# A change to a kernel

A Trainium2 kernel in raw Bass. Each change is traced through the code before it is run; then its result is given, and at the end why.

## The inputs

From the reference program:

~~~python
D_MODEL = 1024
BATCH = 1
SEQ = 1024
DEPTH = 1
DEC_BATCH = 1
DEC_SEQ = 32
PAST_LEN = 512
CHUNK = 64
D_PLE = 256
D_MIX = D_MODEL
D_A = D_MIX // 4
H_A = 4
GMLP_CHUNK = 128
D_B = D_MIX // 4
CONV_W = 3
D_C = D_MIX // 2
H_C = 4
DV_C = D_C // H_C
DK_C = DV_C // 2
GATE_RANK = 16
GATE_TAU = 16.0
D_FF = 2816
EPS = 1e-6
SPLIT_SIZES = (D_A, D_A, D_B, D_B, D_B, H_C * DK_C, H_C * DK_C, D_C, D_C, GATE_RANK)
P_TOT = sum(SPLIT_SIZES)
SPLIT_IDX = tuple(int(s) for s in np.cumsum(SPLIT_SIZES)[:-1])
kernel_name = "hybrid_streaming_gmlp_conv_gla_step"
_drawn_inputs = setup_inputs
def setup_inputs(seed: int = 0) -> dict:
    key = jax.random.key(seed)
    ks = jax.random.split(key, 32)
    def nrm(k, shape, scale=1.0):
        return jax.random.normal(k, shape, jnp.float32) * scale
    def gain(k, shape):
        return 1.0 + 0.05 * jax.random.normal(k, shape, jnp.float32)
    return {
        "x_prompt": nrm(ks[0], (BATCH, SEQ, D_MODEL)),
        "x_sample": nrm(ks[1], (DEC_BATCH, DEC_SEQ, D_MODEL)),
        "p_prompt": nrm(ks[2], (DEPTH, BATCH, SEQ, D_PLE)),
        "p_sample": nrm(ks[3], (DEPTH, DEC_BATCH, DEC_SEQ, D_PLE)),
        "state_conv": nrm(ks[4], (DEPTH, DEC_BATCH, CONV_W - 1, D_B)),
        "state_gla": nrm(ks[5], (DEPTH, DEC_BATCH, H_C, DK_C, DV_C), 0.5),
        "norm_ffn1": gain(ks[6], (DEPTH, D_MODEL)),
        "w_ffn1_gate": nrm(ks[7], (DEPTH, D_MODEL, D_FF), D_MODEL ** -0.5),
        "w_ffn1_up": nrm(ks[8], (DEPTH, D_MODEL, D_FF), D_MODEL ** -0.5),
        "w_ffn1_down": nrm(ks[9], (DEPTH, D_FF, D_MODEL), D_FF ** -0.5),
        "norm_mix": gain(ks[10], (DEPTH, D_MODEL)),
        "w_in": nrm(ks[11], (DEPTH, D_MODEL, P_TOT), D_MODEL ** -0.5),
        "w_s": nrm(ks[12], (DEPTH, H_A, GMLP_CHUNK, GMLP_CHUNK), GMLP_CHUNK ** -0.5),
        "b_s": 1.0 + 0.01 * jax.random.normal(ks[13], (DEPTH, H_A, GMLP_CHUNK), jnp.float32),
        "conv_w": nrm(ks[14], (DEPTH, CONV_W, D_B), CONV_W ** -0.5),
        "w_gate2": nrm(ks[15], (DEPTH, GATE_RANK, H_C * DK_C), GATE_RANK ** -0.5),
        "b_gate2": nrm(ks[16], (DEPTH, H_C * DK_C), 0.1),
        "gla_norm": gain(ks[17], (DEPTH, D_C)),
        "w_o": nrm(ks[18], (DEPTH, D_MIX, D_MODEL), D_MIX ** -0.5),
        "norm_ffn2": gain(ks[19], (DEPTH, D_MODEL)),
        "w_ffn2_gate": nrm(ks[20], (DEPTH, D_MODEL, D_FF), D_MODEL ** -0.5),
        "w_ffn2_up": nrm(ks[21], (DEPTH, D_MODEL, D_FF), D_MODEL ** -0.5),
        "w_ffn2_down": nrm(ks[22], (DEPTH, D_FF, D_MODEL), D_FF ** -0.5),
        "norm_ple": gain(ks[23], (DEPTH, D_MODEL)),
        "w_ple_gate": nrm(ks[24], (DEPTH, D_MODEL, D_MODEL), D_MODEL ** -0.5),
        "w_ple_proj": nrm(ks[25], (DEPTH, D_PLE, D_MODEL), D_PLE ** -0.5),
        "final_norm": gain(ks[26], (D_MODEL,)),
    }
def setup_inputs(seed=0):
    import zlib
    import numpy as np
    out = dict(_drawn_inputs(seed))
    spreads = {}
    factors = {'b_s': 8.0, 'gla_norm': 3.966, 'norm_ffn2': 3.879, 'norm_ple': 8.0}
    for name, (base, spread) in spreads.items():
        noise = np.random.default_rng([zlib.crc32(name.encode()), seed]).standard_normal(out[name].shape)
        drawn = base * np.exp(spread * noise) if base else spread * noise
        out[name] = __import__('jax').numpy.asarray(drawn.astype(out[name].dtype))
    for name, factor in factors.items():
        out[name] = (out[name] * factor).astype(out[name].dtype)
    return out
~~~

## The kernel

This version passes the check below. Parts that the changes do not touch are left out, as marked.

~~~python
from contextlib import ExitStack
import concourse.bass as bass
from concourse import mybir
P = 128
F32 = mybir.dt.float32
F32R = mybir.dt.float32r
ALU = mybir.AluOpType
ACT = mybir.ActivationFunctionType
def hybrid_trunk(nc, a, o):
    (y_prompt, y_sample, conv_prompt, gla_prompt, conv_sample, gla_sample, v_sample) = o
    depth, batch, seq, d_ple = a["p_prompt"].shape
    _, dec_batch, dec, d = a["x_sample"].shape[0:1] + a["x_sample"].shape[0:1] + a["x_sample"].shape[1:]
# ... lines 13 to 15 left out
    KT = d // P
# ... lines 17 to 20 left out
    NTILE = seq // P
# ... lines 22 to 50 left out
            for _ in range(PAIRS):
                for _ in range(2):
                    take_unit(take(SET_A))
                    take_unit(take(SET_B, counted=False))
                for _ in range(2):
                    tiles = [take((SET_A, SET_B)[j % 2]) for j in range(4)]
                    take_unit(tiles[3])
        def down(self, j, pair=PAIRS - 1):
            return j % 2, (self.a, self.b)[j % 2] + STEP * pair + 2 + j // 2
    ffn1 = Ffn()
    g_gl = take(SET_A)
    u_gl = take_unit(g_gl)
    g_va = [take(SET_B), take(SET_A)]
    u_va = [take_unit(g) for g in g_va]
    g_z = [take(SET_B), take(SET_A)]
    g_qkv = [take((SET_B, SET_A)[i % 2]) for i in range(8)]
    u_qkv = [take_unit(g) for g in g_qkv]
    g_big = [take(SET_A) for _ in range(NTILE + 1)]
    u_big = [take_unit(g) for g in g_big]
    g_r = g_big[NTILE:] + [take((SET_B, SET_A)[i % 2]) for i in range(3)]
    u_r = u_big[NTILE:] + [take_unit(g) for g in g_r[1:]]
    g_wo = [take((SET_A, SET_B)[j % 2]) for j in range(KT)]
    u_wo = [take_unit(g) for g in g_wo]
    ffn2 = Ffn()
    g_gate = [take(SET_A) for _ in range(KT)]
    g_proj = [take(SET_B, counted=False) for _ in range(KT)]
# ... lines 77 to 83 stand in the diff
    NROUND = 3
    N_STATE_OUT = 9
    N_MIX_IN = GL_ROWS // rank + heads + 2
    def at_step(value, i, add=STEP):
        return value + add * i
    def used_up(n, i=0):
        if isinstance(i, int):
            n, i = n + STEP * i, 0
            return done[n - 2]
        s, count = done[n - 2 + STEP]
        return s, count - STEP + STEP * i
    ctx = ExitStack()
    with ctx:
        base = (nc.sbuf_base + 63) // 64 * 64
        top = [base]
        def at(name, shape, dt=F32, offset=None):
            n = 4
            for s in shape[1:]:
                n *= s
            if offset is None:
                offset = top[0]
                top[0] += (n + 31) // 32 * 32
            return nc.alloc_sbuf_tensor_at(name, shape, dt, offset=offset)
        x = at("x", [P, KT, T])
        late = x
        xh = at("xh", [P, KT, T], F32R)
        xl = at("xl", [P, KT, T], F32R)
        wst = [at(f"wst{b}", [P, KT, P]) for b in range(2)]
        wh = [at(f"wh{b}", [P, KT, P], F32R) for b in range(2)]
        wl = [at(f"wl{b}", [P, KT, P], F32R) for b in range(2)]
# ... lines 114 to 118 left out
        cols = at("cols", [P, 48])
# ... lines 120 to 156 left out
        decay = at("decay", [P, NPAIR, 2 * NTILE + 1])
        w2 = at("w2", [P, 2 * P])
        ln = at("ln", [P, 16])
        keep_hi = at("keep_hi", [P, P])
        keep_lo = at("keep_lo", [P, P])
        top[0] = max(top[0], ffn_end)
        assert top[0] <= nc.sbuf_usable_end, (top[0], nc.sbuf_usable_end)
        gl = mix[0:GL_ROWS, V_, :]
        gl_parts = at("gl_parts", [P, T], F32R, offset=st_a.manual_sbuf_range[0])[0:GL_ROWS]
        w2_parts = at("w2_parts", [P, 2 * P], F32R, offset=v_n.manual_sbuf_range[0])[0:GL_ROWS]
        ws_in = st_q
        reset = acc
        flat = mix[:].rearrange("p a b -> p (a b)")
        ZW = T + 4
        zp = flat[:, 0:2 * ZW].rearrange("p (c t) -> p c t", c=2)
        cacc = flat[:, 2 * ZW:3 * ZW - 2]
        diag_o = st_a[:].rearrange("p a b -> p (a b)")[:, 0:T]
        r_gate = at("r_gate", [P, T], offset=ke_n.manual_sbuf_range[0])
        osq = acc
        assert ke_n.manual_sbuf_range[0] + T * 4 <= a_t.manual_sbuf_range[1] and 3 * ZW <= 4 * T
        ps = ctx.enter_context(nc.psum_tensor("ps", [P, 8, 512], F32))
        SETS = (0, 3)
        x_dram = nc.dram_tensor("x_spill", [P, KT, T], F32).ap()
        def sem(name):
            return ctx.enter_context(nc.semaphore(name))
# ... lines 182 to 187 stand in the diff
        ones_set = sem("ones_set")
        mask_set = sem("mask_set")
        small_in = sem("small_in")
        gain_in = sem("gain_in")
        x_in = [sem(f"x_in{i}") for i in range(NTILE + 1)]
        rows_t = sem("rows_t")
        cols_set = sem("cols_set")
        xt_full = sem("xt_full")
        xt_dve = sem("xt_dve")
        xt_act = sem("xt_act")
        x_sq = sem("x_sq")
        xh_used = sem("xh_used")
        xg_hi = sem("xg_hi")
        xg_lo = sem("xg_lo")
        sq_set = sem("sq_set")
        sq_added = sem("sq_added")
        rs_cols = sem("rs_cols")
        rms_set = sem("rms_set")
        inv_set = sem("inv_set")
        diag_set = sem("diag_set")
        r_full = sem("r_full")
        r_set = sem("r_set")
        g_silu = sem("g_silu")
        g_silu_r = sem("g_silu_r")
        h_set = sem("h_set")
# ... lines 213 to 313 left out
        X_BANKS = [(3, 5, 1)[t % 3] if t < TILE_ENDS[1] else (3, 5)[t % 2] for t in range(NTILE)] + [7]
# ... lines 315 to 319 left out
        def rows_of(t):
            return slice(t * P, min(t * P + P, T))
        def rank_parts(b, m):
            return wh[b][:, :, 0:GL_ROWS].rearrange("p k (c m r) -> p k c m r", c=3, m=2)[:, :, :, m, :]
        def rank_columns(b):
            return wst[b][:, :, 0:rank].unsqueeze(2).broadcast_to([P, KT, 3, rank])
        def wait_copied(eng, n):
            by_act = sum(t < n for t in BY_ACT)
# ... lines 328 to 335 left out
        def fin_row(t):
            return slice(0, P) if t < NTILE else slice(P - dec, P)
# ... lines 338 to 341 left out
        row_of, n_rows = {}, 0
        for name, n in ROWS:
            row_of[name] = n_rows
            n_rows += n
        assert n_rows <= 48
        GAIN = [row_of[n] for n in ("norm_ffn1", "norm_mix", "norm_ffn2", "norm_ple")]
        def gain(norm, j):
            return cols[:, GAIN[norm] + j:GAIN[norm] + j + 1]
# ... lines 350 to 357 left out
        def _(sp):
            def load(n, src, i=0, dst=None):
                b = n % 2
                if not (isinstance(i, int) and n + STEP * i < 2):
                    sp.wait_ge(w_lo, at_step(n - 1, i))
                sp.dma_start(wst[b][:] if dst is None else dst, src).then_inc(w_landed[b], 16)
            def column_tile(w, cs):
                return w[0, :, cs].rearrange("(k p) n -> p k n", p=P)
            def load_pair(f, wg, wu, wd, i, loaded=0):
# ... lines 367 to 370 left out
                for half in range(2):
                    n = f.unit + 4 + half
                    src = wd[0, bass.ds(i * 2 * P, 2 * P), half * 4 * P:(half + 1) * 4 * P]
                    load(n, src.rearrange("(k p) n -> p k n", p=P), i,
                         wst[n % 2][:].rearrange("p (k q) n -> p k (q n)", k=2))
            ffn_w1 = (a["w_ffn1_gate"], a["w_ffn1_up"], a["w_ffn1_down"])
            ffn_w2 = (a["w_ffn2_gate"], a["w_ffn2_up"], a["w_ffn2_down"])
            def load_row(name, n, signal):
                v = a[name][0] if name != "state_conv" else a[name][0, 0]
                v = v.rearrange("w (c p) -> (w c) p", p=P) if len(v.shape) == 2 else \
                    v.rearrange("(c p) -> c p", p=P)
                sp.dma_start(rows[row_of[name]:row_of[name] + n, :], v).then_inc(signal, 16)
            def load_x(t):
                if t < NTILE:
                    sp.dma_start(xin[:, t, :], a["x_prompt"][0, t * P:t * P + P, :]).then_inc(x_in[t], 16)
                else:
                    sp.dma_start(xin_s[0:dec, :], a["x_sample"][0]).then_inc(x_in[t], 16)
            load_x(0)
            load_row(*ROWS[0], gain_in)
            for t in range(1, TILE_ENDS[0]):
                load_x(t)
            load(ffn1.unit, column_tile(ffn_w1[0], slice(0, P)))
            for t in range(TILE_ENDS[0], TILE_ENDS[1]):
                load_x(t)
            for name, n in ROWS[1:]:
                load_row(name, n, small_in)
            for t in range(TILE_ENDS[1], NTILE + 1):
                load_x(t)
            load(ffn1.unit + 1, column_tile(ffn_w1[1], slice(0, P)))
            load_pair(ffn1, *ffn_w1, 0, loaded=1)
            with sp.Fori(1, PAIRS) as i:
                load_pair(ffn1, *ffn_w1, i)
            load(u_gl, column_tile(a["w_in"], slice(COL_GL, COL_GL + rank)),
                 dst=wst[u_gl % 2][:, :, 0:rank])
            tiles = [COL_VA, COL_VA + 1, COL_Q, COL_Q + 1, COL_K, COL_K + 1, COL_V, COL_V + 1,
                     COL_V + 2, COL_V + 3] + [COL_B + i for i in range(6)] + [COL_U, COL_U + 1] + \
                    [COL_R + i for i in range(heads)]
            for i, c in enumerate(tiles):
                load(u_va[0] + i, column_tile(a["w_in"], slice(c * P, c * P + P)))
                if i == 0:
                    for j in range(KT):
                        s, use = ffn1.down(j)
                        sp.wait_ge(free[s], released[s][use])
                        sp.dma_start(x_dram[:, j, :], x[:, j, :]).then_inc(spilled, 16)
                if i == 1:
                    sp.wait_ge(rs_cols, 1)
                    for m in range(GL_ROWS // rank):
                        sp.dma_start(w2[m * rank:m * rank + rank, :], a["w_gate2"][0]).then_inc(mix_in, 16)
                    for h in range(heads):
                        sp.dma_start(bias[64 * (h % 2):64 * (h % 2) + 64, h // 2, :],
                                     a["b_s"][0, h:h + 1, :].broadcast_to([64, P])).then_inc(mix_in, 16)
                    for e in range(2):
                        sp.dma_start(s_in[64 * e:64 * e + 64, :, :],
                                     a["state_gla"][0, 0].rearrange("(q e) k v -> e k q v", e=2)[e]
                                     ).then_inc(mix_in, 16)
                    sp.dma_start(ws_in[:], a["w_s"][0].rearrange("h i j -> i h j")).then_inc(ws_landed, 16)
            sp.wait_ge(s0_set, NTILE)
            sp.wait_ge(s1_set, NTILE + 1)
            sp.wait_ge(va_n_set, NTILE + 1)
            for dst, s in ((gla_prompt, s0), (gla_sample, s1)):
                for e in range(2):
                    sp.dma_start(dst[0, 0].rearrange("(q e) k v -> e k q v", e=2)[e],
                                 s[64 * e:64 * e + 64, :, :]).then_inc(state_out, 16)
            sp.dma_start(v_sample[0, 0], va_n[0:dec, :]).then_inc(state_out, 16)
            sp.wait_ge(z_set, 2)
            with nc.allow_non_contiguous_dma("two columns of z a stream, 1024 numbers in all"):
                for c in range(2):
                    for dst, end in ((conv_prompt, seq + 2), (conv_sample, ZW)):
                        sp.dma_start(dst[0, 0][:, c * P:c * P + P].rearrange("w p -> p w"),
                                     zp[:, c, end - 2:end]).then_inc(state_out, 16)
            for j in range(KT):
                load(u_wo[j], column_tile(a["w_o"], slice(j * P, j * P + P)))
                if j == 0:
                    sp.wait_ge(ya_set, 2)
                    sp.wait_ge(yb_set, 2)
                    sp.wait_ge(spilled, 16 * KT)
                    sp.dma_start(x[:], x_dram).then_inc(reloaded, 16)
            load_pair(ffn2, *ffn_w2, 0)
            sp.wait_ge(y_lo, KT)
            sp.wait_ge(state_out, 16 * N_STATE_OUT)
            sp.dma_start(pnat[:, 0:NTILE, :], a["p_prompt"][0, 0].rearrange("(t p) c -> p t c", p=P)
                         ).then_inc(p_in, 16)
            sp.dma_start(pnat[0:dec, NTILE, :], a["p_sample"][0, 0]).then_inc(p_in, 16)
            sp.dma_start(wpst[:], a["w_ple_proj"][0].rearrange("(k p) n -> p k n", p=P)).then_inc(p_in, 16)
            with sp.Fori(1, PAIRS) as i:
                load_pair(ffn2, *ffn_w2, i)
            for j in range(KT):
                load(u_ple[j], column_tile(a["w_ple_gate"], slice(j * P, j * P + P)))
                if j == 0:
                    sp.wait_ge(p_copied, NROUND)
                    sp.dma_start(g_final, a["final_norm"].rearrange("(o n) -> o n", o=1)
                                 .broadcast_to([P, d])).then_inc(gf_in, 16)
            for t in range(NTILE + 1):
                sp.wait_ge(fin_set, t + 1)
                if t < NTILE:
                    sp.dma_start(y_prompt[0, t * P:t * P + P, :], y_out(t)).then_inc(outs[t % 4], 16)
                else:
                    sp.dma_start(y_sample[0], y_out(t)[P - dec:P]).then_inc(outs[t % 4], 16)
            for b in range(4):
                sp.wait_ge(outs[b], 16 * len(range(b, NTILE + 1, 4)))
            sp.wait_ge(state_out, 16 * N_STATE_OUT)
        @block.gpsimd
        def _(pool):
            def add_squares(norm):
                for j in range(1, KT):
                    pool.wait_ge(sq_set, KT * (norm - 1) + j + 1)
                    if j > 1:
                        pool.wait_ge(sq_added, (KT - 1) * (norm - 1) + j - 1)
                    pool.tensor_tensor(acc[:], acc[:], sq[:, j % 2, :], ALU.add).then_inc(sq_added, 1)
            def silu_times_r(n_silu, n_h):
                pool.wait_ge(g_silu, n_silu)
                if n_h is not None:
                    pool.wait_ge(h_set, n_h)
                pool.tensor_tensor(sr[:], sg[:], r[:], ALU.mult).then_inc(g_silu_r, 1)
            def ffn_pairs(before):
                def pair(i):
                    n = before + i
                    first = isinstance(n, int) and n == 0
                    silu_times_r(n * 2 + 1, None if first else n * (1 + NB))
                    silu_times_r(n * 2 + 2, n * (1 + NB) + 1)
                pair(0)
                with pool.Fori(1, PAIRS) as i:
                    pair(i)
            pool.memset(ones[:], 1.0).then_inc(ones_set, 1)
            pool.memset(eps[:], EPS).then_inc(ones_set, 1)
            pool.memset(ident[:], 0.0).then_inc(ones_set, 1)
            pool.wait_ge(ones_set, 3)
# ... lines 498 to 504 stand in the diff
            pool.memset(reset[:], 1.0).then_inc(reset_set, 1)
            pool.wait_ge(reset_set, 1)
            pool.memset(reset[:].rearrange("p (b n) -> p b n", n=dec)[:, 0:T // dec:L // dec, 0:1], 0.0
                        ).then_inc(reset_set, 1)
            for m, big in ((keep_hi, 3e38), (keep_lo, -3e38)):
                pool.memset(m[:], big).then_inc(mask_set, 1)
            pool.wait_ge(mask_set, 2)
            for m in (keep_hi, keep_lo):
                pool.memset(m[0:L, L:P], 0.0).then_inc(mask_set, 1)
            pool.wait_ge(mask_set, 4)
            for m in (keep_hi, keep_lo):
                pool.affine_select(out=m[:], in_=m[:], compare_op=ALU.is_ge, fill=0.0, base=0,
                                   pattern=[[1, P]], channel_multiplier=-1).then_inc(mask_set, 1)
            pool.wait_ge(ws_landed, 16)
            pool.memset(ws_in[0:L, :, L:P], 0.0).then_inc(ws_masked, 1)
            pool.memset(ke_n[:], 0.0).then_inc(zeroed, 1)
            pool.memset(s0[:], 0.0).then_inc(zeroed, 1)
            for c in range(NPAIR):
                pool.wait_ge(e_pos, c + 1)
                pool.tensor_copy(decay[:, c, 0:2 * NTILE], mix[:, Q_ + c, L - 1:seq:L])
                pool.tensor_copy(decay[:, c, 2 * NTILE:2 * NTILE + 1], mix[:, Q_ + c, T - 1:T]
                                 ).then_inc(decay_set, 1)
                pool.wait_ge(decay_set, c + 1)
                pool.tensor_tensor(mix[:, Q_ + c, :], mix[:, Q_ + c, :], r[:], ALU.mult).then_inc(e_r, 1)
                pool.wait_ge(e_neg, c + 1)
# ... lines 530 to 547 left out
            for c in range(2):
                pool.memset(zp[:, c, 0:2], 0.0)
                first = row_of["state_conv"] + c
                pool.tensor_copy(zp[:, c, seq + 2:seq + 4], cols[:, first:first + 3:2])
# ... lines 552 to 581 left out
                pool.tensor_tensor(x[:, j, :], x[:, j, :], h32[:], ALU.add).then_inc(x_added, 1)
        @block.scalar
        def _(act):
            def split_hi(n, i=0, width=P):
                b = n % 2
                act.wait_ge(w_landed[b], 16 * (n // 2 + 1 + STEP // 2 * i))
                wait_used(act, n, i)
                if width == rank:
                    act.activation(rank_parts(b, 0), rank_columns(b), ACT.Copy).then_inc(w_hi, 1)
                else:
                    act.activation(wh[b][:], wst[b][:], ACT.Copy).then_inc(w_hi, 1)
            def x_square(t):
                w = P if t < NTILE else dec
                src = xin[:, t, :] if t < NTILE else xin_s[0:dec, :]
                act.wait_ge(x_in[t], 16)
                if t > 0:
                    act.wait_ge(x_sq, t)
                act.activation(sg[0:w, 0:d], src, ACT.Square, accum_out=ss[0:w, t:t + 1]).then_inc(x_sq, 1)
            def x_hi(norm, j):
                act.activation(xh[:, j, :], x[:, j, :], ACT.Copy, scale=gain(norm, j)).then_inc(xg_hi, 1)
            def square(norm, j):
                if j == 0 and norm > 1:
                    act.wait_ge(rs_cols, norm - 1)
                if j > 2:
                    act.wait_ge(sq_added, (KT - 1) * (norm - 1) + j - 2)
                act.activation(acc[:] if j == 0 else sq[:, j % 2, :], x[:, j, :], ACT.Square
# ... lines 608 to 614 stand in the diff
                else:
                    act.wait_ge(rs_cols, norm)
                    sums_ = ps[:, 6, :]
                act.activation(rcol[:, 0:NTILE], sums_[:, 0:NTILE], ACT.Sqrt, bias=eps[:], scale=1.0 / d)
                act.activation(rcol[0:dec, NTILE:NTILE + 1], sums_[0:dec, NTILE:NTILE + 1], ACT.Sqrt,
                               bias=eps[0:dec], scale=1.0 / d).then_inc(rms_set, 1)
            def norm_copies(norm):
                act.wait_ge(r_full, 2 * norm + 1)
                act.activation(r[:, 0:seq].rearrange("p (b n) -> p b n", b=2), ps[:, 6:8, :], ACT.Copy
                               ).then_inc(r_set, 1)
                act.wait_ge(r_full, 2 * norm + 2)
                act.activation(r[:, seq:T], ps[:, 6, 0:dec], ACT.Copy).then_inc(r_set, 1)
            def silu(f, q, i, k):
                act.wait_ge(free[SET_A], at_step(released[SET_A][f.a + q], i))
                if not (isinstance(k, int) and k == 0):
                    act.wait_ge(g_silu_r, k)
                act.activation(sg[:], tg[:], ACT.Silu).then_inc(g_silu, 1)
            def h_part(n, q, cols_):
                act.wait_ge(h_set, n)
                act.activation(hh[:, q, cols_], h32[:, cols_], ACT.Copy).then_inc(h_hi, 1)
            def ffn(f, before, norm, extra=None):
                def pair(i, first=False, last=False):
                    n = f.unit
                    k = before + i
                    split_hi(n + 1, i)
# ... lines 640 to 645 left out
                    silu(f, 0, i, 2 * k)
                    if not first:
                        split_hi(n + 2, i)
                    h_part((1 + NB) * k + 1, 0, slice(0, T))
                    split_hi(n + 3, i)
                    silu(f, 1, i, 2 * k + 1)
                    split_hi(n + 4, i)
                    for blk in range(NB):
                        h_part((1 + NB) * k + 2 + blk, 1, slice(blk * TB, blk * TB + TB))
                    split_hi(n + 5, i)
                    for j in range(KT if last else 0):
                        if j == KT // 2:
                            split_hi(n + 6, i, rank if norm == 0 else P)
                        s, use = f.down(j)
                        act.wait_ge(free[s], released[s][use])
                        square(norm + 1, j)
                        x_hi(norm + 1, j)
                    if not last:
                        split_hi(n + 6, i)
                return pair
            def p_copies():
                for g in range(NROUND):
                    act.wait_ge(p_full, g + 1)
                    w = min(4 * P, T - 4 * P * g)
                    act.activation(p_t[:, :, 4 * P * g:4 * P * g + w], ps[:, 6:8, 0:w], ACT.Copy
# ... lines 671 to 677 stand in the diff
                        act.wait_ge(xt_full, t + 1)
                        act.activation(x[:, :, rows_of(t)], x_ps(t)[:, :, 0:rows_of(t).stop - t * P],
                                       ACT.Copy).then_inc(xt_act, 1)
                copied = TILE_ENDS[blk]
                if blk == 0:
                    split_hi(ffn1.unit)
                    act.wait_ge(cols_set, 1)
                wait_copied(act, copied)
# ... lines 686 to 693 stand in the diff
                pair(i)
            pair(PAIRS - 1, last=True)
            split_hi(u_va[0])
            norm_roots(1)
            split_hi(u_va[1])
            norm_copies(1)
            act.wait_ge(mix_in, 16 * N_MIX_IN)
            act.activation(w2_parts, w2[0:GL_ROWS, :], ACT.Copy).then_inc(w2_set, 1)
            act.wait_ge(free[g_gl[0]], released[g_gl[0]][g_gl[1]])
            act.activation(gl_parts, gl, ACT.Copy).then_inc(gl_set, 1)
            split_hi(u_qkv[0])
            for c in range(NPAIR):
                s, use = g_z[c]
                act.wait_ge(full[s], use + 1)
                act.activation(mix[:, KE + c, :].rearrange("p (b n) -> p b n", b=NB), banks(s), ACT.Abs,
                               bias=cols[:, row_of["b_gate2"] + c:row_of["b_gate2"] + c + 1]
                               ).then_inc(z_abs, 1)
                act.wait_ge(z_abs, c + 1)
                act.activation(mix[:, KE + c, :], mix[:, KE + c, :], ACT.Exp, scale=-1.0).then_inc(z_exp, 1)
                act.wait_ge(z_exp, c + 1)
                act.activation(mix[:, KE + c, :], mix[:, KE + c, :], ACT.Ln, bias=ones[:, 0:1]
                               ).then_inc(z_log, 1)
                if c == 0:
                    split_hi(u_qkv[1])
            split_hi(u_qkv[2])
# ... lines 719 to 727 left out
            def mixers(p, e, w=P):
# ... lines 729 to 743 left out
                act.activation(wh[n % 2][:], wst[n % 2][:], ACT.Copy).then_inc(w_hi, 1)
# ... lines 745 to 767 left out
            def conv_first(c):
# ... lines 769 to 772 left out
                act.activation(cacc, zp[:, c, 0:ZW - 2], ACT.Copy, scale=cols[:, tap:tap + 1]
# ... lines 774 to 847 left out
            def last_sigmoid(blk):
                cs = slice(blk * TB, blk * TB + TB)
# ... lines 850 to 878 left out
        def _(dve):
            def split_lo(n, i=0, width=P):
                b = n % 2
                dve.wait_ge(w_hi, at_step(n + 1, i))
                if width == rank:
                    dve.tensor_tensor(rank_parts(b, 1), rank_columns(b), rank_parts(b, 0).bitcast(F32),
                                      ALU.subtract).then_inc(w_lo, 1)
                else:
                    dve.tensor_tensor(wl[b][:], wst[b][:], wh[b][:].bitcast(F32), ALU.subtract
                                      ).then_inc(w_lo, 1)
            def x_lo(norm, j):
                dve.wait_ge(xg_hi, xg_before(norm) + j + 1)
                dve.scalar_tensor_tensor(xl[:, j, :], x[:, j, :], gain(norm, j), xh[:, j, :].bitcast(F32),
                                         ALU.mult, ALU.subtract).then_inc(xg_lo, 1)
# ... lines 893 to 906 left out
            def ffn(f, before, norm):
                def pair(i, first=False, last=False):
# ... lines 909 to 917 left out
                    def h_lo_part(m, q, cs):
                        dve.wait_ge(h_hi, nh + m)
                        dve.tensor_tensor(hl[:, q, cs], h32[:, cs], hh[:, q, cs].bitcast(F32),
                                          ALU.subtract).then_inc(h_lo, 1)
# ... lines 922 to 934 left out
                    h_lo_part(1, 0, slice(0, T))
                    scale_gate(1)
                    split_lo(n + 4, i)
                    for blk in range(NB):
                        cs = slice(blk * TB, blk * TB + TB)
# ... lines 940 to 946 left out
                                          ).then_inc(h_set, 1)
                        h_lo_part(2 + blk, 1, cs)
                    split_lo(n + 5, i)
                    for j in range(KT):
                        if j == (KT - 2 if last else KT // 2):
                            split_lo(n + 6, i, rank if last and norm == 0 else P)
                        s = j % 2
                        dve.wait_ge(full[s], at_step((f.a, f.b)[s] + 3 + j // 2, i))
                        if i is not None and not first:
                            dve.wait_ge(free[s], at_step(released[s][f.down(j, 0)[1]] - RELEASES[s], i,
                                                         RELEASES[s]))
                        dve.scalar_tensor_tensor(blocks(x[:, j, :]), banks(s), 0.5, blocks(x[:, j, :]),
                                                 ALU.mult, ALU.add).then_inc(free[s], 1)
                        if last and j > 0:
                            x_lo(norm + 1, j - 1)
                    if last:
                        x_lo(norm + 1, KT - 1)
                return pair
            copied = 0
            for blk in range(NB):
                for t in range(copied, TILE_ENDS[blk]):
                    if t not in BY_ACT:
                        dve.wait_ge(xt_full, t + 1)
                        dve.tensor_copy(x[:, :, rows_of(t)], x_ps(t)[:, :, 0:rows_of(t).stop - t * P]
                                        ).then_inc(xt_dve, 1)
# ... lines 972 to 981 stand in the diff
                    dve.wait_ge(xg_hi, KT * blk + j + 1)
                    if blk == 0 and j == 0:
# ... lines 984 to 990 stand in the diff
                pair(i)
            pair(PAIRS - 1, last=True)
            def result(use):
                s, u = use
                dve.wait_ge(full[s], u + 1)
                return banks(s)
            def keep(use, slot):
                src = result(use)
                dve.tensor_tensor(blocks(mix[:, slot, :]), src, blocks(r[:]), ALU.mult
                                  ).then_inc(free[use[0]], 1)
            split_lo(u_va[0])
            finish_norm(1)
            split_lo(u_va[1])
            dve.wait_ge(r_set, 4)
            s, use = g_gl
            dve.wait_ge(full[s], use + 1)
            dve.tensor_tensor(blocks(gl), banks(s)[0:GL_ROWS], blocks(r[0:GL_ROWS]), ALU.mult
                              ).then_inc(free[s], 1)
            dve.wait_ge(w2_set, 1)
            rows_ = slice(2 * GLW, 3 * GLW)
            dve.tensor_tensor(w2_parts[rows_], w2[rows_, :], w2_parts[rows_].bitcast(F32), ALU.subtract
                              ).then_inc(w2_low, 1)
            dve.wait_ge(gl_set, 1)
            rows_ = slice(GLW, 2 * GLW)
            dve.tensor_tensor(gl_parts[rows_], gl[rows_], gl_parts[rows_].bitcast(F32), ALU.subtract
                              ).then_inc(gl_low, 1)
            split_lo(u_qkv[0])
            def z_min(c):
                s, use = g_z[c]
                dve.wait_ge(z_abs, c + 1)
                dve.tensor_scalar(blocks(mix[:, K_ + c, :]), banks(s),
                                  cols[:, row_of["b_gate2"] + c:row_of["b_gate2"] + c + 1], 0.0,
# ... lines 1023 to 1031 left out
            for c in range(NPAIR):
# ... lines 1033 to 1035 left out
                dve.tensor_tensor(mix[:, K_ + c, :], mix[:, K_ + c, :], mix[:, KE + c, :], ALU.subtract
# ... lines 1037 to 1068 left out
            def mixers(p, e, w=P):
# ... lines 1070 to 1074 left out
                dve.wait_ge(w_hi, n + 1 + 2 * p)
                dve.tensor_tensor(wl[n % 2][:], wst[n % 2][:], wh[n % 2][:].bitcast(F32), ALU.subtract
                                  ).then_inc(w_lo, 1)
# ... lines 1078 to 1087 left out
                for m in range(nblk):
                    rs = slice(L * m, min(L * m + L, w))
# ... lines 1090 to 1097 left out
                dve.tensor_scalar(va_n[0:w, :], va, ln[0:w, 6:7], ln[0:w, 9:10], ALU.subtract, ALU.mult
# ... lines 1099 to 1159 left out
            def o_norm(h):
                g = cols[:, row_of["gla_norm"] + h:row_of["gla_norm"] + h + 1]
# ... lines 1162 to 1168 left out
            def conv(c):
                dve.wait_ge(conv_begun, c + 1)
                for m in range(1, 3):
# ... lines 1172 to 1174 left out
                    dve.scalar_tensor_tensor(cacc, zp[:, c, m:m + ZW - 2], cols[:, tap:tap + 1], cacc,
                                             ALU.mult, ALU.add).then_inc(conv_acc, 1)
            def y_part(k):
                dve.wait_ge(y_hi, k + 1)
                dve.tensor_tensor(xl[:, k, :], y_of(k), xh[:, k, :].bitcast(F32), ALU.subtract
# ... lines 1180 to 1223 left out
            dve.tensor_tensor(wpl[:], wpst[:], wph[:].bitcast(F32), ALU.subtract).then_inc(wp_lo, 1)
# ... lines 1225 to 1227 left out
            for c in range(2):
                dve.wait_ge(p_hi, c + 1)
                dve.tensor_tensor(hl[:, c, :], p_t[:, c, :], hh[:, c, :].bitcast(F32), ALU.subtract
# ... lines 1231 to 1249 left out
            def last_gate_scaled(blk):
                cs = slice(blk * TB, blk * TB + TB)
# ... lines 1252 to 1256 left out
            def last_tile_added(blk):
                cs = slice(blk * TB, blk * TB + TB)
# ... lines 1259 to 1292 left out
        def _(pe):
# ... lines 1294 to 1309 left out
            def project(n, s, i=0, ready=None, hooks={}, by_block=None, tell_used=False):
                pe.wait_ge(w_lo, at_step(n + 1, i))
                b = n % 2
                def tile(k, blks):
                    return three_passes(lambda blk: ps[:, SETS[s] + blk, 0:TB], wh[b][:, k, :],
                                        wl[b][:, k, :], xh[:, k, :], xl[:, k, :], blks, k == 0, k == KT - 1)
# ... lines 1316 to 1335 left out
                    last = pe.matmul(ps[0:w, 6, c0 + t:c0 + t + 1], column_sums[:, t * P:t * P + w], ones[:, 0:1],
                                     start=True, stop=True)
                last.then_inc(signal, 1)
            def spread(dg, signal):
                for m in range(2):
                    last = pe.matmul(ps[:, 6 + m, :], ones[:], dg[:, m * 512:m * 512 + 512],
                                     start=True, stop=True)
                last.then_inc(signal, 1)
            def spread_sample(dg, signal):
                pe.matmul(ps[:, 6, 0:dec], ones[0:dec, :], dg[0:dec, seq:T], start=True, stop=True
                          ).then_inc(signal, 1)
            def norm_sums(norm):
                sums(acc, sq_added, (KT - 1) * norm, rs_cols)
            def norm_spread(norm):
                pe.wait_ge(diag_set, norm + 1)
                spread(diag, r_full)
            def norm_spread_sample(norm):
                pe.wait_ge(r_set, 2 * norm + 1)
                spread_sample(diag, r_full)
            def ffn(f, before, norm, last_hooks={}):
                def pair(i, first=False, last=False):
                    k = before + i
                    nh = (1 + NB) * k
                    n = f.unit
                    if not (first and norm == 0):
                        wait_free(SET_A, f.a, i)
# ... lines 1362 to 1368 stand in the diff
                    wait_free(SET_A, f.a + 1, i)
                    project(n + 2, SET_A, i)
                    pe.wait_ge(h_set, nh + 1)
                    project(n + 3, SET_B, i, by_block=True)
                    for j in range(KT):
                        s = j % 2
                        if j % 4 == 0:
                            pe.wait_ge(w_lo, at_step(n + 5 + j // 4, i))
                        if j == 1:
                            pe.wait_ge(h_set, nh + 1 + NB)
                        else:
                            wait_free(s, (f.a, f.b)[s] + 2 + j // 2, i)
                        b = (n + 4 + j // 4) % 2
                        def down(q, blks):
                            m = q * 4 + j % 4
                            return three_passes(lambda blk: ps[:, SETS[s] + blk, 0:TB], wh[b][:, m, :],
                                                wl[b][:, m, :], hh[:, q, :], hl[:, q, :], blks,
                                                q == 0, q == 1)
                        if j == 0:
                            pe.wait_ge(h_lo, nh + 1)
                        last_mm = down(0, range(NB))
                        if j == 0:
                            for blk in range(NB):
                                pe.wait_ge(h_lo, nh + 2 + blk)
                                last_mm = down(1, (blk,))
                        else:
                            last_mm = down(1, range(NB))
                        last_mm.then_inc(full[s], 1)
                return pair
            def x_tile(t):
                pe.wait_ge(x_in[t], 16)
                if t == NTILE:
                    pe.wait_ge(cols_set, 2)
                earlier = [u for u in range(t) if X_BANKS[u] == X_BANKS[t]]
                if earlier:
                    wait_copied(pe, earlier[-1] + 1)
                w = P if t < NTILE else dec
                src = xin[:, t, :] if t < NTILE else xin_s[0:dec, :]
                for j in range(KT):
                    last = pe.transpose(x_ps(t)[:, j, 0:w], src[:, j * P:j * P + P], ident[0:w, 0:w])
                last.then_inc(xt_full, 1)
            def rows_as_columns(n):
                pe.transpose(ps[:, 7, 0:n], rows[0:n, :], ident[0:n, 0:n]).then_inc(rows_t, 1)
            pe.wait_ge(ones_set, 1)
            for _ in range(7):
                pe.matmul(ps[:, 7, 0:P], ones[:], ones[:], start=True, stop=True)
            pe.wait_ge(ones_set, 4)
            x_tile(0)
            pe.wait_ge(gain_in, 16)
            rows_as_columns(KT)
# ... lines 1419 to 1431 stand in the diff
                    last = three_passes(lambda blk: ps[:, blk, 0:TB], wh[0][:, k, :], wl[0][:, k, :],
                                        xh[:, k, :], xl[:, k, :], (blk,), k == 0, k == KT - 1)
            last.then_inc(full[SET_A], 1)
            wait_copied(pe, NTILE + 1)
            pair = ffn(ffn1, 0, 0)
            pair(0, first=True)
            with pe.Fori(1, PAIRS - 1) as i:
                pair(i)
            pair(PAIRS - 1, last=True)
            def project_rank(n, s):
                pe.wait_ge(w_lo, n + 1)
                for k in range(KT):
                    pe.wait_ge(xg_lo, xg_before(1) + k + 1)
                    for x_ in (xh, xl):
                        for blk in range(NB):
                            last = pe.matmul(ps[0:GL_ROWS, SETS[s] + blk, 0:TB], wh[n % 2][:, k, 0:GL_ROWS],
                                             x_[:, k, blk * TB:blk * TB + TB],
                                             start=k == 0 and x_ is xh, stop=k == KT - 1 and x_ is xl)
                    if k == KT - 1:
                        last.then_inc(full[s], 1)
                    if k == 6:
                        norm_sums(1)
            wait_free(*g_gl)
            project_rank(u_gl, SET_A)
            wait_free(*g_va[0])
# ... lines 1457 to 1477 left out
            def mixers(p, e, w=P):
# ... lines 1479 to 1519 left out
                pe.wait_ge(w_lo, n + 1 + 2 * p)
                pe.wait_ge(free[SET_A], released[SET_A][g_big[0][1]] - 1 + t)
                def beside(ks):
                    for k in ks:
                        last = three_passes(lambda blk: ps[:, blk, 0:TB], wh[b][:, k, :], wl[b][:, k, :],
# ... lines 1525 to 1527 left out
                beside((0, 1, 2))
# ... lines 1529 to 1546 left out
                beside((3, 4, 5))
# ... lines 1548 to 1562 left out
                beside((6, 7))
# ... lines 1564 to 1636 left out
            pe.wait_ge(w_lo, n + 1)
            for blk in range(NB):
                for k in range(KT):
# ... lines 1640 to 1642 left out
                    last = three_passes(lambda blk: ps[:, 2 * blk, 0:TB], wh[n % 2][:, k, :], wl[n % 2][:, k, :],
# ... lines 1644 to 1684 left out
~~~

## The check

Each version is built for the chip and then run in the instruction-level simulator with its race detector on. The run must end, and the outputs must be finite and agree with the reference within bounds. A version can fail by a data race, a semaphore race, a deadlock, NaN or inf, wrong values, a read of memory that it has not written, or a refusal by the build. The simulator fills memory that was never written with NaN and refuses most reads of bytes that still belong to an earlier tile. The race detector takes semaphore waits and drains, with what follows from them, as order. Queue order serves between TensorE's matmuls and transposes, except in the row-tile case below; on another engine it does not order a compute instruction's write after an earlier compute instruction's read, whatever the distance. It also counts as data races, when nothing orders them, two engines on one PSUM bank and 32-partition quadrant, reads included; two matmuls from different row tiles of one tiling mode into one bank and quadrant; and two Pool instructions in which different Q7 cores both read or both write the same 16 partitions, the cores being counted from each operand's start partition. A wait on an engine's compute instruction covers its earlier compute instructions. Most reads of SBUF or PSUM bytes last written under another tensor's name are refused, padding included.

## Change 1, to the kernel above

~~~diff
--- before.py
+++ after.py
@@ -77,7 +77,7 @@
     FIN_TILES = [range(0, TB // P), range(TB // P, 2 * TB // P), range(2 * TB // P, NTILE + 1)]
     u_ple = [take_unit(g) for g in g_gate]
     TILE_ENDS = [-(-(b + 1) * TB // P) for b in range(NB)]
-    BY_ACT = [1, 3, 5, 7]
+    BY_ACT = [1, 3, 5, 6, 7]
     def xg_before(norm):
         return KT * (norm + NB - 1) if norm > 0 else 0
     RELEASES = (STEP, STEP - 2)
@@ -182,6 +182,7 @@
         w_landed = [sem(f"w_landed{b}") for b in range(2)]
         w_hi = sem("w_hi")
         w_lo = sem("w_lo")
+        w_lo_pool = sem("w_lo_pool")
         full = [sem("full_a"), sem("full_b")]
         free = [sem("free_a"), sem("free_b")]
         up_block = sem("up_block")
@@ -498,7 +499,9 @@
             pool.affine_select(out=ident[:], in_=ident[:], compare_op=ALU.not_equal, fill=1.0, base=0,
                                pattern=[[-1, P]], channel_multiplier=1).then_inc(ones_set, 1)
             pool.wait_ge(w_hi, 1)
-            pool.tensor_tensor(wl[0][:], wst[0][:], wh[0][:].bitcast(F32), ALU.subtract).then_inc(w_lo, 1)
+            half = slice(0, KT // 2)
+            pool.tensor_tensor(wl[0][:, half], wst[0][:, half], wh[0][:, half].bitcast(F32), ALU.subtract
+                               ).then_inc(w_lo_pool, 1)
             ffn_pairs(0)
             add_squares(1)
             pool.wait_ge(rs_cols, 1)
@@ -608,7 +611,7 @@
                                ).then_inc(sq_set, 1)
             def norm_roots(norm):
                 if norm == 0:
-                    for t in range(TILE_ENDS[0] + 1, NTILE + 1):
+                    for t in range(TILE_ENDS[0], NTILE + 1):
                         x_square(t)
                     act.wait_ge(x_sq, NTILE + 1)
                     sums_ = ss
@@ -671,7 +674,7 @@
                                    ).then_inc(p_copied, 1)
             for t in range(TILE_ENDS[0]):
                 x_square(t)
-            copied, squared = 0, TILE_ENDS[0]
+            copied = 0
             for blk in range(NB):
                 for t in range(copied, TILE_ENDS[blk]):
                     if t in BY_ACT:
@@ -686,8 +689,6 @@
                 cs = slice(blk * TB, blk * TB + TB)
                 for j in range(KT):
                     act.activation(xh[:, j, cs], x[:, j, cs], ACT.Copy, scale=gain(0, j)).then_inc(xg_hi, 1)
-                if blk == 1:
-                    x_square(squared)
             pair = ffn(ffn1, 0, 0)
             pair(0, first=True)
             with act.Fori(1, PAIRS - 1) as i:
@@ -972,10 +973,12 @@
                     if t == 0:
                         dve.wait_ge(rows_t, 1)
                         dve.tensor_copy(cols[:, 0:KT], ps[:, 7, 0:KT]).then_inc(cols_set, 1)
-                    if t == TILE_ENDS[1]:
-                        dve.wait_ge(rows_t, 2)
-                        dve.tensor_copy(cols[:, KT:n_rows], ps[:, 7, KT:n_rows]).then_inc(cols_set, 1)
                 copied = TILE_ENDS[blk]
+                if blk == 0:
+                    dve.wait_ge(w_hi, 1)
+                    half = slice(KT // 2, KT)
+                    dve.tensor_tensor(wl[0][:, half], wst[0][:, half], wh[0][:, half].bitcast(F32),
+                                      ALU.subtract).then_inc(w_lo, 1)
                 wait_copied(dve, copied)
                 cs = slice(blk * TB, blk * TB + TB)
                 for j in range(KT):
@@ -984,7 +987,9 @@
                         dve.wait_ge(cols_set, 1)
                     dve.scalar_tensor_tensor(xl[:, j, cs], x[:, j, cs], gain(0, j), xh[:, j, cs].bitcast(F32),
                                              ALU.mult, ALU.subtract).then_inc(xg_lo, 1)
-            dve.wait_ge(w_lo, 1)
+                    if (blk, j) == (1, 4):
+                        dve.wait_ge(rows_t, 2)
+                        dve.tensor_copy(cols[:, KT:n_rows], ps[:, 7, KT:n_rows]).then_inc(cols_set, 1)
             pair = ffn(ffn1, 0, 0)
             pair(0, first=True)
             with dve.Fori(1, PAIRS - 1) as i:
@@ -1362,7 +1367,7 @@
                         project(n, SET_A, i, (xg_lo, xg_before(norm)) if first else None,
                                 {6: lambda: norm_sums(norm)} if first else last_hooks if last else {})
                     wait_free(SET_B, f.b, i)
-                    at_k = (5, 6) if norm == 0 else (2, 5)
+                    at_k = (6, 7) if norm == 0 else (2, 5)
                     project(n + 1, SET_B, i, None,
                             {at_k[0]: lambda: norm_spread(norm), at_k[1]: lambda: norm_spread_sample(norm)}
                             if first else {})
@@ -1419,13 +1424,14 @@
             for t in range(1, TILE_ENDS[1] - 1):
                 x_tile(t)
             pe.wait_ge(w_lo, 1)
-            beside = {(0, 3): TILE_ENDS[1] - 1, (1, 2): TILE_ENDS[1], (1, 4): TILE_ENDS[1] + 1, (1, 7): NTILE}
+            pe.wait_ge(w_lo_pool, 1)
+            beside = {(0, 3): TILE_ENDS[1] - 1, (1, 1): TILE_ENDS[1], (1, 2): TILE_ENDS[1] + 1, (1, 6): NTILE}
             for blk in range(NB):
                 for k in range(KT):
                     pe.wait_ge(xg_lo, KT * blk + k + 1)
                     if (blk, k) in beside:
                         x_tile(beside[blk, k])
-                    if (blk, k) == (1, 1):
+                    if (blk, k) == (1, 0):
                         pe.wait_ge(small_in, 16 * (len(ROWS) - 1))
                         pe.wait_ge(cols_set, 1)
                         rows_as_columns(n_rows)
~~~

### Trace

1. The hunks, in order.
- `BY_ACT` gains tile 6, so the ACT engine copies x tile 6 out of PSUM.
- New semaphore `w_lo_pool`.
- Pool's subtraction for weight tile 0 shrinks to k 0..3 of `wl[0]`, `wst[0]`, `wh[0]`, and increments `w_lo_pool` in place of `w_lo`.
- `norm_roots(0)` squares tiles from `TILE_ENDS[0]`.
- `squared` goes, and with it the `x_square` after block 1.
- DVE loses the `cols` copy at `t == TILE_ENDS[1]` and gains the k 4..7 half of the subtraction, with `w_lo`.
- DVE loses `dve.wait_ge(w_lo, 1)` and gains the `cols` copy after (1, 4).
- PE hooks move from (5, 6) to (6, 7).
- PE waits on `w_lo_pool`, and the `beside` table and the `rows_as_columns` point move.

2. Sizes. T = 1024 + 32 = 1056. The printed `FIN_TILES` and `TILE_ENDS` treat NB blocks of TB; with NB = 3, TB = 352 and `TILE_ENDS` = [3, 6, 9], which agrees with three ranges in `FIN_TILES`. `X_BANKS` is [3, 5, 1, 3, 5, 1, 3, 5, 7]. A full x tile has 8·128 fp32 = 4 KiB, two banks.

3. `BY_ACT`. Tile 6 belongs to block 2 (tiles 6, 7, 8). ACT takes it under `if t in BY_ACT`, and DVE skips it under `if t not in BY_ACT`. `wait_copied` counts `sum(t < n for t in BY_ACT)` from the same list, so the split of `xt_act` and `xt_dve` follows. ACT copies 1; 3, 5; 6, 7, and DVE copies 0, 2; 4; 8. Each engine's counts stay ascending. This closes.

4. Squares. Tiles 0..2 are squared before the blocks, and `range(3, 9)` does 3..8. Each `x_square(t)` waits `x_sq >= t`, so t = 3 waits for 3 and t = 8 waits for 8. The final wait for 9 is met by nine increments. Nothing is squared twice, and no column of `ss` is missed.

5. `cols` and bank 7. PE at (1, 0) waits `small_in` and `cols_set >= 1`, then writes bank 7 with `rows_as_columns(n_rows)`, making `rows_t` 2. DVE's first read of bank 7 incremented `cols_set`, so that overwrite is ordered. DVE reads bank 7 after (1, 4), with `rows_t >= 2`, and makes `cols_set` 2. Could PE wait for a DVE instruction that waits for PE? PE at (1, 6) calls `x_tile(8)`, which waits `cols_set >= 2`. DVE reaches (1, 4) from `xg_hi >= 13`, which ACT gives after the copies of block 1, whose last tile 5 is issued by PE at (0, 3). The transpose at (1, 0) precedes (1, 6) on PE. There is no cycle. The first columns stay with their earlier writer, and the added copy writes `KT:n_rows` only.

6. Moved x tiles. At (1, 1), tile 6 uses banks 3 and 4, with earlier tile 3, hence `wait_copied(pe, 4)`. At (1, 2), tile 7 uses banks 5 and 6, with earlier tile 4, hence `wait_copied(pe, 5)`. PE has passed `xg_lo >= 9` by then, so all of block 1's tiles were copied. Block 1's sums go to bank 1, whose x tile 5 was copied before those `xg_lo` increments. Tile 8 at (1, 6) goes into bank 7 after `cols_set` 2. This closes. Block 2 needs tiles 6, 7 and 8, all issued before it.

7. The (6, 7) hooks. They put `norm_spread` (banks 6, 7) and `norm_spread_sample` (bank 6) beside a projection into SET_B, banks 3..5. `norm_spread_sample` waits `r_set >= 1`, from ACT's copy after `r_full >= 1`. k = 7 exists for KT = 8, but the hook call is in lines left out. Bank 6 is protected by that `r_set` wait.

8. The split subtraction, destination side. Both halves wait `w_hi >= 1`, so `wh[0]` has been written by ACT. ACT's `split_hi(ffn1.unit)` comes after its block 0 copies, and DVE's wait comes after its own copies; neither needs the other in reverse. PE waits `w_lo >= 1` and `w_lo_pool >= 1` before it reads `wl[0]`, so both halves are written. Unit 2 rewrites `wh[0]` after `wait_used`, which names PE's completion of unit 0; since PE waited for both halves, `wh[0]` and `wl[0]` are safe if that wait counts as its use suggests.

9. The removed `dve.wait_ge(w_lo, 1)`. It kept DVE's later `w_lo` increments after Pool's. Now all `w_lo` increments printed come from DVE, so the count is ordered by one engine. `w_lo_pool` has one increment and one waiter. No semaphore race shows here.

10. The split subtraction, source side: who may overwrite `wst[0]`? In `load`, `b = n % 2`, and for n >= 2 `sp.wait_ge(w_lo, at_step(n - 1, i))` stands before the DMA into `wst[b]`. Unit 0 is `ffn1.unit`, as the use of `wl[0]` and `w_hi >= 1` shows. Unit 2 therefore goes to `wst[0]` after `w_lo >= 1`. Before the change that value was Pool's increment at the end of the whole subtraction, which covered every read of `wst[0]`, together with ACT's read through `w_hi`.

11. After the change, `w_lo` = 1 is DVE's increment, and covers DVE's reads of `wst[0][:, 4:8]`. Pool's `wst[0][:, 0:4]` read signals only `w_lo_pool`, and only PE waits on that. Is Pool's read ordered before DVE's increment by another path? DVE's waits up to there are `xt_full`, `rows_t`, `w_hi >= 1`: the first two come from PE transposes, before PE's `w_lo_pool` wait, and the third comes from ACT before Pool starts. None follows Pool's subtraction.

12. Does SP wait on anything else before unit 2? The printed lines issue x loads, row loads and units 0 and 1, none waiting. Then comes `load_pair(ffn1, *ffn_w1, 0, loaded=1)`; its first four lines are left out, but every load by `load` uses the `w_lo` wait. For n = 2, the DMA writes all of `wst[0]`, k 0..7, 4 KiB a partition, of which the first 2 KiB is Pool's input. Later n have larger `w_lo` targets: n = 4 needs 3, reached after unit 2's split, and hence after PE's use of unit 0. Only n = 2 is exposed.

13. Forecast. The riskiest access is SP's unit 2 DMA write of `wst[0][:, 0:4]` against Pool's read; no semaphore orders them on any schedule, though Pool may often finish first in time. A detector that takes only waits as order should report it. The other places close on printed waits. A data race is expected.

Verdict before the run: it fails with a data race (chance of passing: 8 in 100).

### Result

The version failed with a data race.

~~~text
RaceCondition: Single-core race (core 0)
WRITE(wst0_52) without proper synchronization with prior op READ(wst0_52) which is Pool instruction #10, but this WRITE is only synchronized with Pool instructions through #9. The current op is SDMA packets on HWDGE queue of SP (qSPDynamicHW) engines 0,1,2,3,4,5,6,7,8,9,10,11,12,13,14,15 (#19 on engine 0).
Prior Instruction I-408 :  PL TensorTensor wait:S[w_hi]>=1 out=[dt.float32r@wl0_56_set:[[1024, 128], [1, 512]]] in=[dt.float32@wst0_52_set:[[1024, 128], [1, 512]], dt.float32@wh0_54_set:[[1024, 128], [1, 512]]] op=AluOpType.subtract  update:S[w_lo_pool]++1
Current Instruction I-124 :  SP DMACopy wait:S[w_lo]>=1 out=[dt.float32@wst0_52_set:[[1024, 128], [128, 8], [1, 128]]] in=[dt.float32@in_w_ffn1_gate_set+128:[[2816, 128], [360448, 8], [1, 128]]] queue=qSPDynamicHW mode=Copy oob_is_err=True cce_op=AluOpType.bypass single_packet=False ant_dge_precooked=True  update:S[w_landed0]+=16
~~~

## Trying a fix

Steps 10 to 12 found it: I-124, SP's load of unit 2 into `wst[0]`, waits only `w_lo` >= 1, now DVE's increment, while Pool's I-408 reads k 0..3 and signals `w_lo_pool`. SP must wait on that too; the only exposed load opens this `load_pair`.

~~~diff
--- before.py
+++ after.py
@@ -399,4 +399,5 @@
                 load_x(t)
             load(ffn1.unit + 1, column_tile(ffn_w1[1], slice(0, P)))
+            sp.wait_ge(w_lo_pool, 1)
             load_pair(ffn1, *ffn_w1, 0, loaded=1)
             with sp.Fori(1, PAIRS) as i:
~~~

The new wait puts Pool's read before the unit 2 write, and `w_lo` still covers DVE's half. All x and row loads and units 0 and 1 are issued before it, so Pool's path through `w_hi` cannot wait on SP in return. `w_lo_pool` rises once, from one engine. The remaining risk is a second fault in the moved tiles or the (6, 7) hooks, some of which rest on left-out lines. Chance of passing: 87 in 100.

The patched version passed the check.

The pass confirms that the added wait closes the reported pair and that no second fault lay behind it in the simulator; the patched version was not run on a chip. The patch cures the fault and keeps the whole split. It gives up only a unit 2 load that starts before Pool's half ends. That unit 2 "opens this `load_pair`" rests partly on four left-out lines. The moved tiles and hooks passed only together.

## Why change 1 failed

The rule is the check's: semaphore waits and drains, with what follows from them, give order, and an increment covers only reads that are ordered before it. Before the change, Pool's single subtraction itself carried `.then_inc(w_lo, 1)`, so the wait in `load` covered that read.

The result on a chip can be wrong too: the Trainium skill's architecture page calls unsynchronised concurrent access to the same memory a real hazard. If the DMA landed first, Pool would subtract from the wrong weights (not run).

The trace in hindsight. Steps 10 to 12 decided it, and they hold. Step 8 rested on the left-out body of `wait_used`, step 7 on the left-out hook call and step 12 on the four left-out lines of `load_pair`. The message settles the last for unit 2; the simulator pass of the patched version reports no fault at the other two.

To carry over. When one instruction is split across two engines and one half gets a new semaphore, list every waiter on the old semaphore, including the DMA that refills the source buffer, and check that each is still ordered after those reads and writes of both halves that its own access conflicts with or depends on.
